# A change to a kernel

A Trainium2 kernel in raw Bass. Each change is traced through the code before it is run; then its result is given, and at the end why.

## The inputs

From the reference program:

~~~python
D_MODEL = 1024
BATCH = 1
SEQ = 256
DEPTH = 2
N_MIXERS = 2
N_HEADS = 4
QK_DIM = D_MODEL // (2 * N_HEADS)
V_DIM = D_MODEL // N_HEADS
CHUNK = 128
GATE_CAP = 15.0
CONV_WIDTH = 3
D_FF = 4 * D_MODEL
EPS = 1e-6
N_MLSTM_LAYERS = (DEPTH + 1) // 2
N_CONV_LAYERS = DEPTH // 2
QK_COLS = N_HEADS * QK_DIM
MLSTM_IN = 2 * QK_COLS + 2 * D_MODEL + 2 * N_HEADS
CONV_IN = 3 * D_MODEL
DEPTH_2 = 1
N_MEM = 256
D_MIX = D_MODEL
RET_WIDTH = D_MIX // 2
RET_HEADS = 4
RET_HEAD_DIM = RET_WIDTH // RET_HEADS
POOL_WIDTH = D_MIX - RET_WIDTH
POOL_WINDOWS = (2, 4, 8, 16)
POOL_GROUP = POOL_WIDTH // len(POOL_WINDOWS)
IN_COLS = 4 * RET_WIDTH + POOL_WIDTH
ROPE_BASE = 10000.0
XA_HEADS = 4
XA_HEAD_DIM = D_MODEL // XA_HEADS
D_FF_2 = ((8 * D_MODEL // 3 + 255) // 256) * 256
_drawn_inputs = setup_inputs
def setup_inputs(seed=0):
    out = dict(first_inputs(seed))
    for name, value in second_inputs(seed + 1).items():
        if name != "x":
            out[name + "_2"] = value
    return out
def setup_inputs(seed=0):
    import zlib
    import numpy as np
    out = dict(_drawn_inputs(seed))
    spreads = {}
    factors = {'mix_norm_g_2': 8.0,
     'ret_gn_g_2': 8.0,
     'pool_scale_2': 3.168,
     'xa_norm_g_2': 8.0,
     'mem_norm_g_2': 8.0,
     'ffn_norm_g_2': 8.0,
     'ffn_conv_b_2': 39.329}
    for name, (base, spread) in spreads.items():
        noise = np.random.default_rng([zlib.crc32(name.encode()), seed]).standard_normal(out[name].shape)
        drawn = base * np.exp(spread * noise) if base else spread * noise
        out[name] = __import__('jax').numpy.asarray(drawn.astype(out[name].dtype))
    for name, factor in factors.items():
        out[name] = (out[name] * factor).astype(out[name].dtype)
    return out
~~~

## The kernel

This version passes the check below. Parts that the changes do not touch are left out, as marked.

~~~python
import math
from contextlib import ExitStack
import numpy as np
import concourse.bass as bass
from concourse import mybir
P = 128
T = 256
TT = T // P
D = 1024
C = D // P
F1 = 4 * D
F2 = ((8 * D // 3 + 255) // 256) * 256
# ... lines 13 to 15 left out
RW = D // 2
RH = RW // NH
XH = D // NH
# ... lines 19 to 22 left out
BLOCKED = -1.0e30
SLAB = 16 * P
HALF = SLAB // 2
RAW = 4
HL = 2
# ... lines 28 to 36 left out
SLAB0, GROUP0, DRAIN = {}, {}, []
# ... lines 38 to 40 left out
    SLAB0[_name], GROUP0[_name] = _s, _g
# ... lines 42 to 55 left out
FC = F2 // P
NORMS = ["pre", "pre", "post", "pre", "post", "pre", "post", "pre", "post", "pre", "pre", "pre", "last"]
def build(nc, xT, memT, pos, weights, wgate, params, poolw, tri, mask, select, decay, freq, recount, out):
# ... lines 59 to 61 left out
    with ctx:
        place = [nc.sbuf_base + (-nc.sbuf_base) % 64]
        def sb(name, shape, dt, at=None):
            size = int(np.prod(shape[1:])) * 4
            if at is None:
                off = place[0]
                place[0] += (size + 31) // 32 * 32
            else:
                off = at[0]
                at[0] += (size + 31) // 32 * 32
            return nc.alloc_sbuf_tensor_at(name, list(shape), dt, offset=off)
        def sem(name):
            return ctx.enter_context(nc.semaphore(name))
        raw = [sb(f"raw{i}", [P, SLAB], f32) for i in range(RAW)]
# ... lines 76 to 78 left out
        xnH = sb("xnH", [P, C, T], f32r)
        xnL = sb("xnL", [P, C, T], f32r)
# ... lines 81 to 84 left out
        ident = sb("ident", [P, P], f32)
        ones = sb("ones", [P, P], f32)
        par = sb("par", [P, NPAR], f32)
# ... lines 88 to 93 stand in the diff
        rmem = sb("rmem", [P, TT], f32)
        scratch = place[0]
        at = [scratch]
        y = sb("y", [P, C, T], f32, at)
        squares = sb("squares", [P, 4, 2, T], f32, at)
        sq = [squares[:, i, :, :] for i in range(4)]
# ... lines 100 to 106 left out
        part = sb("part", [P, T], f32, at)
        at = [scratch]
        mem = sb("mem", [P, C, T], f32, at)
# ... lines 110 to 126 left out
        mixH = sb("mixH", [P, C, T], f32r, at)
        mixL = sb("mixL", [P, C, T], f32r, at)
# ... lines 129 to 134 left out
        trit = sb("trit", [P, P], f32, at)
        maskt = sb("maskt", [P, T], f32, at)
        selt = sb("selt", [NH, NH, P], f32, at)
# ... lines 138 to 144 left out
        mixf = sb("mixf", [P, 2, T], f32, used2)
        wg = sb("wg", [P, C, 2 * NH], f32, at)
# ... lines 147 to 176 left out
        rv = sb("rv", [P, TT, RW], f32, at)
        rsg = sb("rsg", [P, NH, T], f32, at)
# ... lines 179 to 182 left out
        ro = sb("ro", [P, NH, T], f32, at)
# ... lines 184 to 189 left out
        PADW = 16
        upl = [sb(f"upl{i}", [P, 2, PADW + T], f32, at2) for i in range(2)]
# ... lines 192 to 197 stand in the diff
        assert at[0] <= scratch + C * T * 4
        at = [mixer]
# ... lines 200 to 210 left out
        pn = ctx.enter_context(nc.psum_tensor("pn", [P, 512], f32))
        pa = ctx.enter_context(nc.psum_tensor("pa", [P, 512], f32))
        pb = ctx.enter_context(nc.psum_tensor("pb", [P, 512], f32))
        pc = ctx.enter_context(nc.psum_tensor("pc", [P, 512], f32))
        bank_of = (pb, pc, pn, pa)
        s_raw = [sem(f"raw_loaded{i}") for i in range(RAW)]
        s_hi, s_lo = sem("weights_hi"), sem("weights_lo")
        s_slab = sem("slab_done")
        s_half = sem("first_half_done")
        s_first = sem("first_half_loaded")
        s_group = sem("glu_group_done")
# ... lines 222 to 228 stand in the diff
        s_Rs = sem("R_kept")
        s_t, s_xadd, s_xaddV = sem("y_scaled"), sem("x_added_pool"), sem("x_added_dve")
        s_mmH, s_mm = sem("mem_hi"), sem("mem_ready")
        s_dch, s_ach, s_pch = sem("dve_chain"), sem("act_chain"), sem("pool_chain")
        s_mixH, s_mix = sem("mix_hi"), sem("mix_ready")
        s_relu, s_hs, s_hidH, s_hid = sem("relu_ready"), sem("h_squared"), sem("hidden_hi"), sem("hidden_ready")
        s_gates, s_gz, s_gt, s_gcap, s_sp = [sem("g_" + n) for n in ("mm", "z", "tanh", "cap", "softplus")]
        s_wgs, s_cum, s_av, s_avT, s_mrow, s_mT, s_md, s_em = [
            sem("m_" + n) for n in ("wgs", "cum", "av", "avT", "mrow", "mT", "md", "em")]
        s_osig = sem("o_sigmoid")
        s_S, s_darg, s_dexp, s_P, s_num, s_numk = [sem("a_" + n) for n in ("S", "darg", "dexp", "P", "num", "numk")]
        s_hms, s_hr, s_hn, s_hT, s_mixf = [sem("h_" + n) for n in ("ms", "r", "n", "T", "mixf")]
        s_u, s_cv, s_cf = [sem("c_" + n) for n in ("u", "tap", "out")]
        s_pos, s_rc = sem("r_pos"), sem("r_consts")
# ... lines 243 to 248 stand in the diff
        s_xs, s_xneg, s_xe, s_xpn, s_xT, s_xpT, s_xo = [
# ... lines 250 to 256 stand in the diff
            return ap.rearrange("p (a t) -> p a t", a=1).to_broadcast([P, 2, T])
        def slot(g):
            return po[g % 2]
# ... lines 260 to 265 stand in the diff
            if ends[p] == 15:
                return s_slab, s + 1
# ... lines 268 to 271 left out
        @block.sync
        def _(sp):
# ... lines 274 to 292 stand in the diff
                sp.wait_ge(s_lo, s * 2 - 6)
                sp.dma_start(raw[slot_][:, :], weights[s, :, :]).then_inc(s_raw[slot_], 16)
            stop = SLAB0["rq"] // RAW + 1
            with sp.Fori(1, stop) as i:
                for j in range(RAW):
                    load(i * RAW + j, j)
            sp.wait_ge(s_slab, SLAB0["f6"])
            for dst, src in [(decayt[:, :, :], decay), (poolwt[:, :, :], poolw), (recountt[:, :, :], recount)]:
                sp.dma_start(dst, src).then_inc(s_rc, 16)
            with sp.Fori(stop, SLABS // RAW) as i:
                for j in range(RAW):
                    load(i * RAW + j, j)
# ... lines 305 to 311 stand in the diff
        def _(pe):
            def weights_ready(s, half):
# ... lines 314 to 351 left out
            def phase_slab(name, i, aH, aL, by_token=False, ready=None, between={}):
                s, g = SLAB0[name] + i, GROUP0[name] + i
                slot_free(g)
                if by_token:
                    slab_by_token(s, s % HL, slot(g), aH, aL, between)
                else:
                    slab(s, s % HL, slot(g), aH, aL, ready=ready, between=between)
            def fill(n, between={}):
                if n == 4:
                    pe.wait_ge(s_mm, 4)
                phase_slab(f"f{n}", 0, memH, memL, by_token=n >= 4, between=between)
            def norm_sums(n):
                if n:
                    pre, other = kept_before(n)
                    if NORMS[n - 1] == "pre":
                        pe.wait_ge(s_Rs, pre)
                    else:
# ... lines 369 to 381 stand in the diff
                for t in range(TT):
# ... lines 383 to 389 stand in the diff
                    pe.wait_ge(s_md, 1)
                if h >= 2:
# ... lines 392 to 395 left out
                pe.matmul(row[:, 0:T], selt[:, h, :], mrow[0][:, P:P + T], start=True, stop=True).then_inc(s_S, 1)
            def numerator(h):
                pe.wait_ge(s_P, NH)
                pe.wait_ge(s_drain["A"], h + 1)
                if h == 0:
                    pe.wait_ge(s_darg, NH)
                else:
                    pe.wait_ge(s_numk, h)
                pe.matmul(pc[:, 0:VD + 1], prob[h][:, 0:P], vx[:, 0, h, :], start=True, stop=True)
                pe.matmul(pb[:, 0:VD + 1], prob[h][:, P:T], vx[:, 0, h, :], start=True, stop=False)
                pe.matmul(pb[:, 0:VD + 1], prob[h][:, T:T + P], vx[:, 1, h, :], start=False, stop=True)\
                    .then_inc(s_num, 1)
            def turn_head(h):
                pe.wait_ge(s_hn, h + 1)
                if h == 0:
                    pe.wait_ge(s_Rs, 2)
                else:
                    pe.wait_ge(s_mixf, h)
                for e in range(2):
                    for t in range(TT):
                        mm = pe.transpose(pn[:, e * T + t * P:e * T + t * P + P],
                                          hn[h % 2][:, t, e * P:(e + 1) * P], ident[:, :])
                mm.then_inc(s_hT, 1)
            def gates():
                pe.wait_ge(s_wgs, 1)
                for t in range(TT):
                    for k in range(C):
                        mm = pe.matmul(pa[:, t * 8:t * 8 + 8], x[:, k, t * P:(t + 1) * P], wgs[:, k, :], start=k == 0,
# ... lines 424 to 429 stand in the diff
                pe.matmul(pa[:, NH:2 * NH], trit[:, :], softp[:, 1, :], start=True, stop=False)
                pe.matmul(pa[:, NH:2 * NH], ones[:, :], softp[:, 0, :], start=False, stop=True).then_inc(s_cum, 1)
            def turn_a():
                pe.wait_ge(s_av, 1)
                for t in range(TT):
                    mm = pe.transpose(pb[0:NH, t * P:(t + 1) * P], av[:, t, :], ident[:, :])
                mm.then_inc(s_avT, 1)
            def turn_maxima():
                pe.wait_ge(s_mrow, 1)
                pe.wait_ge(s_Rs, 1)
                for t in range(TT):
                    mm = pe.transpose(pn[:, t * NH:(t + 1) * NH], mrow[0][:, P + t * P:P + (t + 1) * P], ident[0:NH, 0:NH])
# ... lines 442 to 446 left out
            pe.wait_ge(s_set, 1)
            phase_slab("qk", 0, xnH, xnL, ready=(s_xn, 0))
            phase_slab("qk", 1, xnH, xnL, between=norm(0))
            phase_slab("qk", 2, xnH, xnL, between={0: gates})
            phase_slab("qk", 3, xnH, xnL, between={6: log_sums})
            phase_slab("v", 0, xnH, xnL, by_token=True, between={1: turn_a})
# ... lines 453 to 464 stand in the diff
                for i in range(4):
                    phase_slab(name, i, mixH, mixL, ready=(s_mix, mix0) if i == 0 else None, between=between if i == 0 else {})
                fillers(names, n_norm)
            def mlp(layer, feed, n_norm, names):
# ... lines 469 to 471 left out
                for j in range(4):
                    phase_slab(up, j, xnH, xnL, ready=(s_xn, 4 * feed) if j == 0 else None,
                               between=norm(n_norm) if j == 1 else {})
# ... lines 475 to 495 left out
            def ret_scores(h):
                pe.wait_ge(s_rqk, 4)
                if h >= 2:
                    pe.wait_ge(s_rs, h - 1)
                bank = pc if h % 2 else pa
                pe.matmul(bank[:, 0:T], rk[:, h, 0:P], rq[:, h, :], start=True, stop=True)
                pe.matmul(bank[:, T:T + P], rk[:, h, P:T], rq[:, h, P:T], start=True, stop=True).then_inc(s_rS, 1)
# ... lines 503 to 525 left out
            def head_squares():
                pe.wait_ge(s_ro, NH)
                for h in range(NH):
                    for t in range(TT):
                        mm = pe.matmul(pn[:, h * TT + t:h * TT + t + 1], rosq[:, h, t * P:(t + 1) * P], ones[:, 0:1],
                                       start=True, stop=True)
                mm.then_inc(s_rsum, 1)
            def head_spread(h):
                pe.wait_ge(s_rdiag, h + 1)
                bank, c = pc if h >= 2 else pa, h % 2 * T
                for t in range(TT):
                    mm = pe.matmul(bank[:, c + t * P:c + (t + 1) * P], ones[:, :], rdiag[h % 2][:, t, :], start=True, stop=True)
                mm.then_inc(s_rR, 1)
# ... lines 539 to 554 stand in the diff
                if h == 0:
                    pe.wait_ge(s_drain["V"], DRAIN[GROUP0["f3"]][1])
                elif h == 1:
                    pe.wait_ge(s_Rs, kept_before(10)[0] + 1)
                else:
                    pe.wait_ge(s_xe, h - 1)
                for t in range(TT):
                    for c in range(2):
                        mm = pe.matmul(bank[:, t * T:(t + 1) * T], xq[h % 2][:, c, t * P:(t + 1) * P], memk[:, 2 * h + c, :],
# ... lines 564 to 622 left out
        def _(act):
            def split(b, i=None, turns=0, halves=(0, 1)):
                if i is None and b >= SLABS:
                    return
                loaded = 16 * (b // RAW + 1)
                for half in halves:
                    if b == 0 and half == 0:
                        act.wait_ge(s_first, 16)
                    else:
                        act.wait_ge(s_raw[b % RAW], loaded if i is None else i * (16 * turns // RAW) + loaded)
                    if b >= HL:
                        act.wait_ge((s_half, s_slab)[half], b - 1 if i is None else i * turns + (b - 1))
                    hs = slice(half * HALF, (half + 1) * HALF)
                    act.activation(wH[b % HL][:, hs], raw[b % RAW][:, hs], ACT.Copy).then_inc(s_hi, 1)
            chain = [0]
            def link(instruction):
# ... lines 639 to 652 stand in the diff
                for c in (2 * p, 2 * p + 1):
                    act.activation(memH[:, c, :], mem[:, c, :], ACT.Identity, scale=col("gmem", c)).then_inc(s_mmH, 1)
                act.activation(sq[p], mem[:, 2 * p:2 * p + 2, :], ACT.Square).then_inc(s_sq, 1)
            def keep_R(n, dst):
                act.wait_ge(s_R, n + 1)
                act.activation(dst, pn[:, 128:128 + T], ACT.Copy).then_inc(s_Rs, 1)
            def group(name, i):
                act.wait_ge(s_slab, SLAB0[name] + i + 1)
# ... lines 661 to 667 left out
            def keep_y(psum, g, gain):
                act.activation(squares[:, g, :, :], psum[:, :, 0:T], ACT.Square).then_inc(s_sq, 1)
                for e in range(2):
                    if isinstance(g, int):
                        dst, by = y[:, 2 * g + e, :], col(gain, 2 * g + e)
                    else:
                        dst, by = y[:, bass.ts(g * 2 + e, 1), :], par[:, bass.ts(g * 2 + (PCOL[gain] + e), 1)]
                    k = act.activation(dst, psum[:, e, 0:T], ACT.Identity, scale=by)
                k.then_inc(s_drain["A"], 1)
# ... lines 677 to 682 stand in the diff
            feed_pair(1, "g00", (s_x[1], 16))
            split(0, halves=(1,))
            feed_pair(2, "g00", (s_x[2], 16))
# ... lines 686 to 709 left out
            def keep_numerator(h):
                act.wait_ge(s_num, h + 1)
                if h:
                    act.wait_ge(s_numk, h)
                if h >= 2:
                    act.wait_ge(s_hn, h - 1)
                for t, bank in enumerate((pc, pb)):
                    act.activation(num[h % 2][:, t, :], bank[:, 0:VD + 1], ACT.Copy)
                    k = act.activation(junk[:, :], bank[:, 0:VD], ACT.Square, accum_out=ssq[:, h, t:t + 1])
                    if t == 0:
                        link(k)
                k.then_inc(s_numk, 1)
# ... lines 722 to 731 left out
            split(v0 + 4)
            keep_vx(2)
            decays(2)
# ... lines 735 to 763 stand in the diff
                    split(nxt)
# ... lines 765 to 773 stand in the diff
            def mlp(layer, gain, n_norm):
                up, down = f"up{layer}", f"down{layer}"
                s0 = SLAB0[up]
                d0 = DRAIN[GROUP0[up]][1]
                def square(n, i=None):
# ... lines 779 to 781 left out
                    act.activation(hsq[n % 2][:, :, :], hrelu[n % 2][:, :, :], ACT.Square).then_inc(s_hs, 1)
                    act.wait_ge(s_hs, at(16 * layer + n + 1))
                    dst = hH[:, 2 * n:2 * n + 2, :] if i is None else hH[:, bass.ts(i * 4 + n, 2), :]
# ... lines 785 to 799 left out
                s0 = SLAB0[down]
                with act.Fori(0, 2) as i:
# ... lines 802 to 811 stand in the diff
            boundary("f1", 1, "g10")
            c0 = SLAB0["cin"]
# ... lines 814 to 845 left out
            def keep_o(h):
                act.wait_ge(s_rO, h + 1)
                act.activation(ro[:, h, :], bank_of[h][:, 0:T], ACT.Copy)
                act.activation(rosq[:, h, :], bank_of[h][:, 0:T], ACT.Square).then_inc(s_ro, 1)
# ... lines 850 to 860 left out
            u0 = SLAB0["ru"]
# ... lines 862 to 867 left out
            for h in range(NH):
                keep_o(h)
            split(u0 + 6)
# ... lines 871 to 879 stand in the diff
                split(SLAB0["out2"] + i + 2)
                feed_pair(i, "gxa", residual("out2")(i))
# ... lines 882 to 941 left out
            def behind(n, i=None):
# ... lines 943 to 947 left out
                else:
                    m = n // 2
                    act.wait_ge(s_fh, at(m + 1, 2))
                    dst = hH[:, 2 * m:2 * m + 2, :] if i is None else hH[:, bass.ts(i * 2 + m, 2), :]
                    act.activation(dst, cval[:, :, :], ACT.Copy).then_inc(s_fH, 1)
# ... lines 953 to 958 left out
            with act.Fori(0, (FT // 2 - 2) // 4) as i:
                for j in range(4):
# ... lines 961 to 966 stand in the diff
                split(s)
# ... lines 968 to 976 stand in the diff
            def link(instruction):
                chain[0] += 1
                instruction.then_inc(s_dch, 1)
                dve.wait_ge(s_dch, chain[0])
            def split(b, i=None, turns=0, halves=(0, 1)):
                if i is None and b >= SLABS:
                    return
                for half in halves:
                    hs = slice(half * HALF, (half + 1) * HALF)
# ... lines 986 to 998 stand in the diff
                    k = dve.scalar_tensor_tensor(xnL[:, c, :], x[:, c, :], col(gain, c), xnH[:, c, :].bitcast(f32),
                                                 ALU.mult, ALU.subtract)
                k.then_inc(s_xn, 1)
# ... lines 1002 to 1007 left out
            def mean_square(n):
                dve.wait_ge(s_sum, n + 1)
                dve.tensor_scalar(ms[:, :], pn[:, 0:TT], 1.0 / D, EPS, ALU.mult, ALU.add).then_inc(s_ms, 1)
            def diagonal(n):
                r = rmem if n == 1 else rtok
                dve.wait_ge(s_r, n + 1)
                for t in range(TT):
                    k = dve.tensor_scalar(diag[:, t, :], ident[:, :], r[:, t:t + 1], None, ALU.mult)
                k.then_inc(s_diag, 1)
# ... lines 1017 to 1023 left out
            def mix_lo(src, pair, n):
                dve.wait_ge(s_mixH, n + 1)
                dve.tensor_tensor(mixL[:, 2 * pair:2 * pair + 2, :], src, mixH[:, 2 * pair:2 * pair + 2, :].bitcast(f32),
                                  ALU.subtract).then_inc(s_mix, 1)
# ... lines 1028 to 1031 left out
            dve.memset(vx[:, :, :, VD:VD + 1], 1.0).then_inc(s_set, 1)
            dve.wait_ge(s_par, 16)
            feed_pair(0, 0, "g00")
            split(0, halves=(0,))
            feed_pair(0, 1, "g00")
            split(0, halves=(1,))
# ... lines 1038 to 1050 stand in the diff
            split(3)
            dve.wait_ge(s_gates, 1)
# ... lines 1053 to 1109 left out
            def gated(h):
                dve.wait_ge(s_hT, h + 1)
                dve.wait_ge(s_osig, h + 1)
                if h:
                    dve.wait_ge(s_mix, h)
                for e in range(2):
                    k = dve.scalar_tensor_tensor(mixf[:, e, :], pn[:, e * T:(e + 1) * T], col("ghn", 2 * h + e),
                                                 sigo[:, 2 * h + e, :], ALU.mult, ALU.mult)
                k.then_inc(s_mixf, 1)
            def keep_o(i):
                keep("o", i, sigo[:, 2 * i:2 * i + 2, :])
            def fill_keys(h):
# ... lines 1122 to 1127 stand in the diff
                .then_inc(s_md, 1)
            probabilities(0)
# ... lines 1130 to 1137 left out
            split(8, halves=(1,))
            exponents(3)
            probabilities(3)
# ... lines 1141 to 1169 stand in the diff
                split(nxt, halves=(0,))
                mean_square(n)
                split(nxt, halves=(1,))
                diagonal(n)
# ... lines 1174 to 1189 stand in the diff
                for i in range(3):
                    split(SLAB0[name] + i + 2)
            def norm_and_split(n, s):
# ... lines 1193 to 1196 left out
                dve.wait_ge(s_Rs, kept_before(n)[0] + 1)
# ... lines 1198 to 1285 left out
            def decayed(h):
                dve.wait_ge(s_rS, h + 1)
                dve.wait_ge(s_rc, 48)
                bank = pc if h % 2 else pa
                dve.tensor_tensor(rs[h][:, 0:T], bank[:, 0:T], decayt[:, h, :], ALU.mult)
                dve.tensor_tensor(rs[h][:, T:T + P], bank[:, T:T + P], decayt[:, h, 0:P], ALU.mult).then_inc(s_rs, 1)
            def ret_diagonal(h):
                if h >= 2:
                    dve.wait_ge(s_rR, h - 1)
# ... lines 1295 to 1321 stand in the diff
            keep("rg", 0, rsg[:, 0:2, :])
            split(u0 + 6, halves=(1,))
            dve.wait_ge(s_rsum, 1)
            dve.tensor_scalar(rms8[:, :, :], pn[:, 0:NH * TT].rearrange("p (h t) -> p h t", h=NH), 1.0 / RH, EPS, ALU.mult,
                              ALU.add).then_inc(s_rms, 1)
            mix_lo(yret[:, :, :], 1, 9)
# ... lines 1328 to 1339 stand in the diff
                    .then_inc(s_drain["V"], 1)
            for i in range(4):
                residual("out2", i)
# ... lines 1343 to 1430 left out
            for s in range(s0 + 2, SLABS + 2):
                split(s)
                for p in range(4):
                    if (44 * (p + 1) - 1) // 16 == s - 2 - s0:
                        dve.wait_ge(*group_done(p))
                        xs = x[:, 2 * p:2 * p + 2, :]
# ... lines 1437 to 1447 stand in the diff
            def link(instruction):
                chain[0] += 1
                instruction.then_inc(s_pch, 1)
                pool.wait_ge(s_pch, chain[0])
            def add_squares(n):
# ... lines 1453 to 1462 stand in the diff
                pool.tensor_tensor(r[:, :], ms[:, :], minus_half[:, 0:TT], ALU.pow).then_inc(s_r, 1)
            def norm(n):
                add_squares(n)
                factor(n)
            def add_to_x(n):
                for p in (1, 3):
                    pool.wait_ge(s_t, 4 * n + p + 1)
                    xs = x[:, 2 * p:2 * p + 2, :]
# ... lines 1471 to 1536 left out
            def product(m, i=None):
# ... lines 1538 to 1544 left out
                pool.tensor_tensor(hL[:, hs, :], cval[:, :, :], hH[:, hs, :].bitcast(f32), ALU.subtract).then_inc(s_f, 1)
            product(0)
            with pool.Fori(0, (FT // 4 - 1) // 2) as i:
# ... lines 1548 to 1553 stand in the diff
    return a.reshape(-1, P, SLAB)
def _stream(w):
# ... lines 1556 to 1567 left out
    rqk, rv, rg, ru = i2[:, :2 * RW], i2[:, 2 * RW:3 * RW], i2[:, 3 * RW:4 * RW], i2[:, 4 * RW:]
    wo2 = f["w_out_2"][0]
    gate, val = (_slabs(a) for a in np.split(f["ffn_w_up_2"][0], 2, axis=1))
    weights = cat([
        _slabs(q), _slabs(k), _slabs(vv), _slabs(o),
        _slabs(f["w_out_mlstm"][0]), fill_v[0:1], fill_k[0:1], _slabs(f["w_mlp_up"][0]), _slabs(f["w_mlp_down"][0]),
        fill_k[1:2], cin, _slabs(f["w_out_conv"][0]), fill_v[1:2], fill_k[2:3],
        _slabs(f["w_mlp_up"][1]), _slabs(f["w_mlp_down"][1]), fill_v[2:3], fill_k[3:4],
        _slabs(rqk), _slabs(ru), _slabs(rv), _slabs(rg),
# ... lines 1577 to 1591 left out
    tri = np.stack([(s <= l[:, :P]).astype(np.float32), np.eye(P, dtype=np.float32)])
    mask = np.where(s <= l, 0.0, BLOCKED).astype(np.float32)
    select = np.zeros((NH, NH, P), np.float32)
    for h in range(NH):
        select[h, h] = 1.0
# ... lines 1597 to 1608 left out
def kernel(**inputs):
# ... lines 1610 to 1613 left out
    for name, a in _lay_out(inputs).items():
        a = np.ascontiguousarray(a)
        arrays[f"in_{name}"] = a
        args.append(nc.dram_tensor(f"in_{name}", a.shape, mybir.dt.from_np(a.dtype), kind="ExternalInput").ap())
    args.append(nc.dram_tensor("out", (P, C, T), mybir.dt.float32, kind="ExternalOutput").ap())
# ... lines 1619 to 1621 left out
~~~

## The check

Each version is built for the chip and then run in the instruction-level simulator with its race detector on. The run must end, and the outputs must be finite and agree with the reference within bounds. A version can fail by a data race, a semaphore race, a deadlock, NaN or inf, wrong values, a read of memory that it has not written, or a refusal by the build. The simulator fills memory that was never written with NaN and refuses most reads of bytes that still belong to an earlier tile. The race detector takes semaphore waits and drains, with what follows from them, as order. Queue order serves between TensorE's matmuls and transposes, except in the row-tile case below; on another engine it does not order a compute instruction's write after an earlier compute instruction's read, whatever the distance. It also counts as data races, when nothing orders them, two engines on one PSUM bank and 32-partition quadrant, reads included; two matmuls from different row tiles of one tiling mode into one bank and quadrant; and two Pool instructions in which different Q7 cores both read or both write the same 16 partitions, the cores being counted from each operand's start partition. A wait on an engine's compute instruction covers its earlier compute instructions. Most reads of SBUF or PSUM bytes last written under another tensor's name are refused, padding included.

## Change 1, to the kernel above

~~~diff
--- before.py
+++ after.py
@@ -88,6 +88,7 @@
         Rs = sb("Rs", [P, T], f32)
         Rm = sb("Rm", [P, T], f32)
         diag = sb("diag", [P, TT, P], f32)
+        warm = sb("warm", [P, 1], f32)
         ms = sb("ms", [P, TT], f32)
         minus_half = sb("minus_half", [P, 2 * NH], f32)
         rtok = sb("rtok", [P, TT], f32)
@@ -192,6 +193,7 @@
         sl = [sb(f"sl{i}", [P, PADW + T], f32, at2) for i in range(2)]
         assert at2[0] <= hidden_end, at2
         pooled, yret = ropc, rops
+        ret_y = (yret, pooled)
         at = [scratch]
         rs = [sb(f"rs{i}", [P, T + P], f32, at) for i in range(NH)]
         rdiag = [sb(f"rdiag{i}", [P, TT, P], f32, at) for i in range(2)]
@@ -222,7 +224,7 @@
         s_drain = {"A": sem("drained_act"), "V": sem("drained_dve")}
         s_par, s_cst, s_mem = sem("params_loaded"), sem("consts_loaded"), sem("mem_loaded")
         s_x = [sem(f"x_loaded{i}") for i in range(4)]
-        s_set = sem("constants_set")
+        s_set, s_causal = sem("constants_set"), sem("masks_loaded")
         s_xnH, s_xn = sem("xn_hi"), sem("xn_ready")
         s_sq, s_sqa = sem("squares"), sem("squares_added")
         s_sum, s_ms, s_r, s_diag, s_R = sem("sumsq"), sem("mean_sq"), sem("r_ready"), sem("diag_ready"), sem("R_done")
@@ -243,6 +245,7 @@
         s_trig, s_trigd = sem("r_angle"), sem("r_trig")
         s_rot, s_ropc, s_rops, s_rqk = [sem("r_" + n) for n in ("rot", "cos", "sin", "qk")]
         s_rS, s_rs, s_rO, s_ro = [sem("r_" + n) for n in ("S", "s", "O", "o")]
+        s_rscaled = sem("r_scaled")
         s_rsg, s_rsum, s_rms, s_rr, s_rdiag, s_rR, s_ry = [
             sem("r_" + n) for n in ("silu", "sum", "ms", "r", "diag", "R", "y")]
         s_pool, s_pw, s_pf = [sem("p_" + n) for n in ("pooled", "mm", "out")]
@@ -250,7 +253,8 @@
             sem("x_" + n) for n in ("s", "neg", "exp", "norm", "T", "pT", "o")]
         s_fa, s_fc, s_fcd, s_fs, s_fh, s_fH, s_f = [
             sem("f_" + n) for n in ("a", "tap", "conv", "silu", "h", "hi", "ready")]
-        s_outv, s_out = sem("out_ready"), sem("stored")
+        s_gained = sem("output_gained")
+        s_outv, s_outp, s_out = sem("out_ready_dve"), sem("out_ready_pool"), sem("stored")
         def col(name, i=0, n=1):
             return par[:, PCOL[name] + i:PCOL[name] + i + n]
         def over_pair(ap):
@@ -260,6 +264,9 @@
         def kept_before(norm):
             pre = sum(k == "pre" for k in NORMS[:norm])
             return pre, norm - pre
+        def squares_added(norm):
+            pre, other = kept_before(norm)
+            return 4 * pre + 3 * other
         def group_done(p):
             ends = [(2 * FC * (q + 1) - 1) % 16 for q in range(p + 1)]
             s = SLAB0["fdown"] + (2 * FC * (p + 1) - 1) // 16
@@ -274,19 +281,18 @@
             sp.dma_start(x[:, 0:2, :], xT[:, 0:2, :]).then_inc(s_x[0], 16)
             sp.dma_start(par[:, :], params).then_inc(s_par, 16)
             sp.dma_start(raw[0][:, 0:HALF], weights[0, :, 0:HALF]).then_inc(s_first, 16)
-            for p in range(1, 4):
+            sp.dma_start(x[:, 2:4, :], xT[:, 2:4, :]).then_inc(s_x[1], 16)
+            sp.dma_start(raw[0][:, HALF:], weights[0, :, HALF:]).then_inc(s_raw[0], 16)
+            for p in range(2, 4):
                 sp.dma_start(x[:, 2 * p:2 * p + 2, :], xT[:, 2 * p:2 * p + 2, :]).then_inc(s_x[p], 16)
-            for s in range(RAW):
-                first = HALF if s == 0 else 0
-                sp.dma_start(raw[s][:, first:], weights[s, :, first:]).then_inc(s_raw[s], 16)
-                if s == 0:
-                    for k, (dst, src) in enumerate([(ident[:, :], tri[1, :, :]), (wg[:, :, :], wgate), (trit[:, :], tri[0, :, :]),
-                                     (maskt[:, :], mask), (selt[:, :, :], select)]):
-                        sp.dma_start(dst, src).then_inc(s_cst, 16)
-                        if k == 0:
-                            sp.wait_ge(s_cst, 16)
-                    sp.wait_ge(s_cst, 80)
-                    sp.dma_start(mem[:, :, :], memT).then_inc(s_mem, 16)
+            sp.dma_start(raw[1][:, :], weights[1, :, :]).then_inc(s_raw[1], 16)
+            for dst, src in [(ident[:, :], tri[1, :, :]), (wg[:, :, :], wgate)]:
+                sp.dma_start(dst, src).then_inc(s_cst, 16)
+            sp.dma_start(raw[2][:, :], weights[2, :, :]).then_inc(s_raw[2], 16)
+            for dst, src in [(trit[:, :], tri[0, :, :]), (maskt[:, :], mask), (selt[:, :, :], select)]:
+                sp.dma_start(dst, src).then_inc(s_causal, 16)
+            sp.dma_start(raw[3][:, :], weights[3, :, :]).then_inc(s_raw[3], 16)
+            sp.dma_start(mem[:, :, :], memT).then_inc(s_mem, 16)
             for dst, src in [(posi[:, :], pos.partition_broadcast(P)), (freqt[:, :], freq)]:
                 sp.dma_start(dst, src).then_inc(s_pos, 16)
             def load(s, slot_):
@@ -305,7 +311,10 @@
             for s in range(SLABS // RAW * RAW, SLABS):
                 load(s, s % RAW)
             for p in range(4):
-                sp.wait_ge(s_outv, p + 1)
+                if p < 3:
+                    sp.wait_ge(s_outv, p + 1)
+                else:
+                    sp.wait_ge(s_outp, 1)
                 sp.dma_start(out[:, 2 * p:2 * p + 2, :], y[:, 2 * p:2 * p + 2, :]).then_inc(s_out, 16)
             sp.wait_ge(s_out, 64)
         @block.tensor
@@ -369,13 +378,15 @@
                         pe.wait_ge(s_t, 4 * other)
                 if n == 1:
                     pe.wait_ge(s_darg, NH)
-                pe.wait_ge(s_sqa, 3 * n + 3)
+                pe.wait_ge(s_sqa, squares_added(n + 1))
                 pe.wait_ge(s_sq, 4 * n + 4)
                 for t in range(TT):
                     tc = slice(t * P, t * P + P)
-                    squared = [sq[0][:, 0, tc], sq[3][:, 0, tc], sq[3][:, 1, tc]]
-                    for k, part in enumerate(squared):
-                        mm = pe.matmul(pn[:, t:t + 1], part, ones[:, 0:1], start=k == 0, stop=k == 2)
+                    squared = [sq[0][:, 0, tc], sq[3][:, 0, tc]]
+                    if NORMS[n] != "pre":
+                        squared.append(sq[3][:, 1, tc])
+                    for k, chunk in enumerate(squared):
+                        mm = pe.matmul(pn[:, t:t + 1], chunk, ones[:, 0:1], start=k == 0, stop=k == len(squared) - 1)
                 mm.then_inc(s_sum, 1)
             def norm_spread(n):
                 pe.wait_ge(s_diag, n + 1)
@@ -383,7 +394,7 @@
                     mm = pe.matmul(pn[:, 128 + t * P:128 + (t + 1) * P], ones[:, :], diag[:, t, :], start=True, stop=True)
                 mm.then_inc(s_R, 1)
             def norm(n):
-                return {0: lambda: norm_sums(n), 3: lambda: norm_spread(n)}
+                return {1: lambda: norm_sums(n), 4: lambda: norm_spread(n)}
             def scores(h):
                 bank, row = (pc, pn) if h % 2 else (pa, pb)
                 if h == 1:
@@ -424,6 +435,7 @@
                                        stop=k == C - 1)
                 mm.then_inc(s_gates, 1)
             def log_sums():
+                pe.wait_ge(s_causal, 48)
                 pe.wait_ge(s_sp, 1)
                 pe.wait_ge(s_gz, 1)
                 pe.matmul(pa[:, 0:NH], trit[:, :], softp[:, 0, :], start=True, stop=True)
@@ -453,12 +465,14 @@
             phase_slab("v", 1, xnH, xnL, by_token=True, between={2: first_scores, 4: turn_maxima, 6: lambda: scores(1)})
             phase_slab("v", 2, xnH, xnL, by_token=True, between={4: lambda: scores(2)})
             phase_slab("v", 3, xnH, xnL, by_token=True, between={1: lambda: scores(3)})
-            phase_slab("o", 0, xnH, xnL, between={0: lambda: norm_sums(1), 4: lambda: norm_spread(1), 6: lambda: numerator(0)})
-            phase_slab("o", 1, xnH, xnL, between={3: lambda: numerator(1)})
-            phase_slab("o", 2, xnH, xnL, between={0: lambda: numerator(2), 3: lambda: turn_head(0), 7: lambda: numerator(3)})
-            phase_slab("o", 3, xnH, xnL, between={2: lambda: turn_head(1), 5: lambda: turn_head(2), 7: lambda: turn_head(3)})
+            phase_slab("o", 0, xnH, xnL, between={0: lambda: numerator(0), 1: lambda: norm_sums(1), 4: lambda: norm_spread(1),
+                                                  5: lambda: numerator(1)})
+            phase_slab("o", 1, xnH, xnL, between={1: lambda: turn_head(0), 2: lambda: numerator(2), 5: lambda: turn_head(1),
+                                                  6: lambda: numerator(3)})
+            phase_slab("o", 2, xnH, xnL, between={4: lambda: turn_head(2)})
+            phase_slab("o", 3, xnH, xnL, between={5: lambda: turn_head(3)})
             def fillers(names, n_norm):
-                fill(names[0], {1: lambda: norm_sums(n_norm), 6: lambda: norm_spread(n_norm)})
+                fill(names[0], {1: lambda: norm_sums(n_norm), 5: lambda: norm_spread(n_norm)})
                 for n in names[1:]:
                     fill(n)
             def out_phase(name, mix0, names, n_norm, between={}):
@@ -539,16 +553,15 @@
             for i in range(4):
                 phase_slab("rq", i, xnH, xnL, ready=(s_xn, 16) if i == 0 else None, between=norm(9) if i == 1 else {})
             phase_slab("ru", 0, xnH, xnL)
-            phase_slab("ru", 1, xnH, xnL, between={0: lambda: ret_scores(0), 4: lambda: ret_scores(1)})
-            phase_slab("rv", 0, xnH, xnL, by_token=True, between={0: lambda: ret_scores(2), 4: lambda: ret_scores(3)})
+            phase_slab("ru", 1, xnH, xnL, between={3: lambda: ret_scores(0), 5: lambda: ret_scores(1)})
+            phase_slab("rv", 0, xnH, xnL, by_token=True, between={1: lambda: ret_scores(2), 4: lambda: ret_scores(3)})
             phase_slab("rv", 1, xnH, xnL, by_token=True, between={5: lambda: pool_product(0)})
             phase_slab("rg", 0, xnH, xnL, between={2: lambda: ret_values(0), 3: lambda: ret_values(1), 4: lambda: ret_values(2),
                                                    5: lambda: ret_values(3)})
             phase_slab("rg", 1, xnH, xnL, between={0: lambda: pool_product(1), 1: head_squares, 5: lambda: head_spread(0),
-                                                   6: lambda: head_spread(1), 7: lambda: head_spread(2)})
+                                                   6: lambda: (head_spread(1), head_spread(2)), 7: lambda: head_spread(3)})
             for i in range(4):
-                phase_slab("out2", i, mixH, mixL, ready=(s_mix, 8) if i == 0 else None,
-                           between={0: lambda: head_spread(3)} if i == 0 else {})
+                phase_slab("out2", i, mixH, mixL, ready=(s_mix, 8) if i == 0 else None)
             def xa_scores(h):
                 pe.wait_ge(s_drain["V"], DRAIN[GROUP0["wq"] + h][1])
                 bank = pn if h % 2 else pa
@@ -639,14 +652,15 @@
                 chain[0] += 1
                 instruction.then_inc(s_ach, 1)
                 act.wait_ge(s_ach, chain[0])
-            def feed_pair(p, gain, ready):
+            def feed_hi(p, gain, ready):
                 act.wait_ge(*ready)
                 for c in (2 * p, 2 * p + 1):
                     act.activation(xnH[:, c, :], x[:, c, :], ACT.Identity, scale=col(gain, c)).then_inc(s_xnH, 1)
+            def feed_squares(p):
                 act.activation(sq[p], x[:, 2 * p:2 * p + 2, :], ACT.Square).then_inc(s_sq, 1)
-            def feed(gain, ready):
-                for p in range(4):
-                    feed_pair(p, gain, ready(p))
+            def feed_pair(p, gain, ready):
+                feed_hi(p, gain, ready)
+                feed_squares(p)
             def mem_pair(p):
                 act.wait_ge(s_mem, 16)
                 act.wait_ge(s_sum, 1)
@@ -677,6 +691,8 @@
             def mix_hi(src, pair, done):
                 act.wait_ge(*done)
                 act.activation(mixH[:, 2 * pair:2 * pair + 2, :], src, ACT.Copy).then_inc(s_mixH, 1)
+            act.wait_ge(s_set, 1)
+            act.activation(warm[:, :], ones[:, 0:1], ACT.Square)
             act.wait_ge(s_par, 16)
             feed_pair(0, "g00", (s_x[0], 16))
             split(0, halves=(0,))
@@ -735,29 +751,31 @@
             decays(3)
             split(v0 + 5)
             keep_vx(3)
+            keep_numerator(0)
             split(v0 + 6, halves=(0,))
             keep_R(1, Rm[:, :])
+            keep_numerator(1)
             split(v0 + 6, halves=(1,))
-            keep_numerator(0)
             gate_o(0)
-            keep_numerator(1)
-            split(v0 + 7)
+            keep_numerator(2)
+            split(v0 + 7, halves=(0,))
+            mix_hi(mixf[:, :, :], 0, (s_mixf, 1))
+            keep_numerator(3)
+            split(v0 + 7, halves=(1,))
             gate_o(1)
-            keep_numerator(2)
-            split(v0 + 8, halves=(0,))
-            mix_hi(mixf[:, :, :], 0, (s_mixf, 1))
-            split(v0 + 8, halves=(1,))
-            keep_numerator(3)
+            mix_hi(mixf[:, :, :], 1, (s_mixf, 2))
+            split(v0 + 8)
             gate_o(2)
-            mix_hi(mixf[:, :, :], 1, (s_mixf, 2))
-            split(v0 + 9)
             mix_hi(mixf[:, :, :], 2, (s_mixf, 3))
+            split(v0 + 9, halves=(0,))
             gate_o(3)
+            split(v0 + 9, halves=(1,))
             mix_hi(mixf[:, :, :], 3, (s_mixf, 4))
             def out_phase(name, gain):
                 for i in range(4):
+                    split(SLAB0[name] + i + 2, halves=(0,))
                     keep_y(group(name, i), i, gain)
-                    split(SLAB0[name] + i + 2)
+                    split(SLAB0[name] + i + 2, halves=(1,))
             def boundary(filler, post, gain, value=None):
                 nxt = SLAB0[filler] + 2
                 if value is not None:
@@ -765,9 +783,12 @@
                     fill_values(value)
                     nxt += 1
                 for p in range(4):
-                    feed_pair(p, gain, (s_xadd if p % 2 else s_xaddV, 2 * post + p // 2 + 1))
+                    feed_hi(p, gain, (s_xadd if p % 2 else s_xaddV, 2 * post + p // 2 + 1))
                     if p == 1:
                         split(nxt, halves=(0,))
+                    if p:
+                        feed_squares(p - 1)
+                feed_squares(3)
                 split(nxt, halves=(1,))
             def fill_values(h):
                 keep_values(f"f{4 + h}", 0, lambda t: memv[:, t, h * XH:(h + 1) * XH], rmem, 2)
@@ -802,10 +823,11 @@
                     for j in range(2):
                         for kk in range(4):
                             b = s0 + 4 * j + kk
+                            split(b + 2, i, 8, halves=(0,))
                             if kk == 3:
                                 act.wait_ge(s_slab, i * 8 + (b + 1))
                                 keep_y(slot(GROUP0[down] + j), i * 2 + j, gain)
-                            split(b + 2, i, 8)
+                            split(b + 2, i, 8, halves=(1,))
             out_phase("out0", "g01")
             boundary("f4", 0, "g02", 0)
             mlp(0, "g03", 3)
@@ -871,9 +893,9 @@
             silu_g(0)
             pool_out(1)
             split(u0 + 7)
-            mix_hi(yret[:, :, :], 2, (s_ry, 1))
+            mix_hi(ret_y[0][:, :, :], 2, (s_ry, 1))
             silu_g(1)
-            mix_hi(yret[:, :, :], 3, (s_ry, 2))
+            mix_hi(ret_y[1][:, :, :], 3, (s_ry, 2))
             def residual(name):
                 return lambda p: (s_drain["V"], DRAIN[GROUP0[name] + p][1])
             for i in range(4):
@@ -961,6 +983,11 @@
                     split(s0 + 4 + j, i, 4)
                     behind(1 + j, i)
                     taps(2 + j, i)
+            def last_squares(p):
+                feed_squares(p)
+                for c in (2 * p, 2 * p + 1):
+                    k = act.activation(y[:, c, :], x[:, c, :], ACT.Identity, scale=col("gfin", c))
+                k.then_inc(s_gained, 1)
             s0 = SLAB0["fdown"]
             behind(FT // 2 - 1)
             for s in range(s0 + 2, SLABS):
@@ -968,9 +995,10 @@
                 for p in range(4):
                     if (44 * (p + 1) - 1) // 16 == s - 2 - s0:
                         act.wait_ge(s_drain["V"], DRAIN[GROUP0["fdown"] + p][1])
-                        act.activation(sq[p], x[:, 2 * p:2 * p + 2, :], ACT.Square).then_inc(s_sq, 1)
+                        last_squares(p)
             act.wait_ge(s_drain["V"], DRAIN[GROUP0["fdown"] + 3][1])
-            act.activation(sq[3], x[:, 6:8, :], ACT.Square).then_inc(s_sq, 1)
+            last_squares(3)
+            keep_R(12, Rs[:, :])
         @block.vector
         def _(dve):
             chain = [0]
@@ -986,13 +1014,6 @@
                     dve.wait_ge(s_hi, 2 * b + half + 1 if i is None else i * (2 * turns) + (2 * b + half + 1))
                     dve.tensor_tensor(wL[b % HL][:, hs], raw[b % RAW][:, hs], wH[b % HL][:, hs].bitcast(f32), ALU.subtract)\
                         .then_inc(s_lo, 1)
-            def feed(n, gain):
-                for c in range(C):
-                    dve.wait_ge(s_xnH, C * n + c + 1)
-                    k = dve.scalar_tensor_tensor(xnL[:, c, :], x[:, c, :], col(gain, c), xnH[:, c, :].bitcast(f32),
-                                                 ALU.mult, ALU.subtract)
-                    if c % 2:
-                        k.then_inc(s_xn, 1)
             def feed_pair(n, p, gain):
                 for c in (2 * p, 2 * p + 1):
                     dve.wait_ge(s_xnH, C * n + c + 1)
@@ -1038,13 +1059,13 @@
             feed_pair(0, 2, "g00")
             feed_pair(0, 3, "g00")
             split(1)
-            dve.wait_ge(s_cst, 80)
+            mean_square(0)
+            split(2, halves=(0,))
+            dve.wait_ge(s_cst, 32)
+            diagonal(0)
             dve.tensor_tensor(wgs[:, :, :], wg[:, :, :],
                               col("g00", 0, C).rearrange("p (c o) -> p c o", o=1).to_broadcast([P, C, 2 * NH]), ALU.mult)\
                 .then_inc(s_wgs, 1)
-            mean_square(0)
-            split(2, halves=(0,))
-            diagonal(0)
             split(2, halves=(1,))
             dve.wait_ge(s_Rs, 1)
             keep("qk", 0, qT[:, 0:2, :])
@@ -1122,6 +1143,7 @@
                 dve.wait_ge(s_Rs, 2)
                 keep(f"f{h}", 0, memk[:, 2 * h:2 * h + 2, :], Rm[:, :])
             split(6)
+            dve.wait_ge(s_causal, 48)
             exponents(0)
             dve.wait_ge(s_mT, 1)
             dve.tensor_tensor(mdiff[:, :, :], nb[:, :, :], pn[:, 0:TT * NH].rearrange("p (t h) -> p t h", t=TT), ALU.subtract)\
@@ -1141,29 +1163,30 @@
             mean_square(1)
             split(9)
             diagonal(1)
+            normalise(0)
             keep_o(0)
             split(10, halves=(0,))
-            normalise(0)
+            gated(0)
+            normalise(1)
             split(10, halves=(1,))
+            mix_lo(mixf[:, :, :], 0, 0)
             keep_o(1)
-            normalise(1)
-            split(11)
-            gated(0)
-            mix_lo(mixf[:, :, :], 0, 0)
+            gated(1)
             normalise(2)
+            split(11, halves=(0,))
+            mix_lo(mixf[:, :, :], 1, 1)
+            normalise(3)
+            split(11, halves=(1,))
             keep_o(2)
+            gated(2)
             split(12, halves=(0,))
-            gated(1)
-            mix_lo(mixf[:, :, :], 1, 1)
+            mix_lo(mixf[:, :, :], 2, 2)
             split(12, halves=(1,))
-            normalise(3)
-            gated(2)
-            mix_lo(mixf[:, :, :], 2, 2)
+            keep_o(3)
             split(13, halves=(0,))
-            keep_o(3)
             gated(3)
+            split(13, halves=(1,))
             mix_lo(mixf[:, :, :], 3, 3)
-            split(13, halves=(1,))
             def boundary(n, post, filler, feeds, gain, key):
                 nxt = SLAB0[filler] + 1
                 two = nxt == SLAB0[f"f{key}"]
@@ -1174,16 +1197,24 @@
                 if two:
                     split(nxt + 1, halves=(0,))
                 dve.wait_ge(s_R, n + 1)
-                for p in range(4):
+                def scale(p):
                     ys = y[:, 2 * p:2 * p + 2, :]
                     dve.tensor_tensor(ys, ys, over_pair(pn[:, 128:128 + T]), ALU.mult).then_inc(s_t, 1)
-                    if p % 2:
-                        dve.wait_ge(s_t, 4 * post + p)
-                        xs, ys = x[:, 2 * p - 2:2 * p, :], y[:, 2 * p - 2:2 * p, :]
-                        dve.tensor_tensor(xs, xs, ys, ALU.add).then_inc(s_xaddV, 1)
+                def add(p):
+                    dve.wait_ge(s_t, 4 * post + p + 1)
+                    xs, ys = x[:, 2 * p:2 * p + 2, :], y[:, 2 * p:2 * p + 2, :]
+                    dve.tensor_tensor(xs, xs, ys, ALU.add).then_inc(s_xaddV, 1)
+                scale(0)
+                add(0)
+                scale(1)
+                scale(2)
+                feed_pair(feeds, 0, gain)
+                scale(3)
+                add(2)
                 if two:
                     split(nxt + 1, halves=(1,))
-                feed(feeds, gain)
+                for p in (1, 2, 3):
+                    feed_pair(feeds, p, gain)
                 fill_keys(key)
                 split(nxt + 2 if two else nxt + 1)
             def out_phase(name):
@@ -1295,27 +1326,32 @@
                 for t in range(TT):
                     k = dve.tensor_scalar(rdiag[h % 2][:, t, :], ident[:, :], rr8[:, h, t:t + 1], None, ALU.mult)
                 k.then_inc(s_rdiag, 1)
-            def ret_out(hp):
+            def ret_scaled(hp):
                 bank = pc if hp else pa
                 dve.wait_ge(s_rR, 2 * hp + 2)
                 for e in range(2):
                     k = dve.scalar_tensor_tensor(ro[:, 2 * hp + e, :], ro[:, 2 * hp + e, :], col("gret", 2 * hp + e),
                                                  bank[:, e * T:(e + 1) * T], ALU.mult, ALU.mult)
-                link(k)
+                k.then_inc(s_rscaled, 1)
+            def ret_out(hp):
+                dve.wait_ge(s_rscaled, hp + 1)
                 dve.wait_ge(s_rsg, hp + 1)
-                dve.wait_ge(s_mix, 9 + hp + 1)
-                dve.tensor_tensor(yret[:, :, :], ro[:, 2 * hp:2 * hp + 2, :], rsg[:, 2 * hp:2 * hp + 2, :], ALU.mult)\
+                if hp == 0:
+                    dve.wait_ge(s_mix, 10)
+                dve.tensor_tensor(ret_y[hp][:, :, :], ro[:, 2 * hp:2 * hp + 2, :], rsg[:, 2 * hp:2 * hp + 2, :], ALU.mult)\
                     .then_inc(s_ry, 1)
             u0 = SLAB0["ru"]
             split(u0 + 2)
             keep("ru", 0, upl[0][:, :, PADW:])
-            split(u0 + 3)
+            split(u0 + 3, halves=(0,))
+            decayed(0)
+            split(u0 + 3, halves=(1,))
+            decayed(1)
             keep("ru", 1, upl[1][:, :, PADW:])
-            decayed(0)
-            decayed(1)
-            split(u0 + 4)
+            split(u0 + 4, halves=(0,))
             decayed(2)
             decayed(3)
+            split(u0 + 4, halves=(1,))
             split(u0 + 5)
             split(u0 + 6, halves=(0,))
             mix_lo(yret[:, :, :], 0, 8)
@@ -1328,12 +1364,15 @@
             dve.wait_ge(s_rr, 1)
             for h in range(NH):
                 ret_diagonal(h)
+            ret_scaled(0)
             ret_out(0)
+            ret_scaled(1)
             keep("rg", 1, rsg[:, 2:4, :])
-            mix_lo(yret[:, :, :], 2, 10)
+            mix_lo(ret_y[0][:, :, :], 2, 10)
             ret_out(1)
-            mix_lo(yret[:, :, :], 3, 11)
-            split(u0 + 7)
+            split(u0 + 7, halves=(0,))
+            mix_lo(ret_y[1][:, :, :], 3, 11)
+            split(u0 + 7, halves=(1,))
             def residual(name, i):
                 psum = group(name, i)
                 dve.tensor_tensor(x[:, 2 * i:2 * i + 2, :], x[:, 2 * i:2 * i + 2, :], psum[:, :, 0:T], ALU.add)\
@@ -1437,11 +1476,11 @@
                         dve.tensor_tensor(xs, xs, slot(GROUP0["fdown"] + p)[:, :, 0:T], ALU.add).then_inc(s_drain["V"], 1)
             mean_square(12)
             diagonal(12)
-            dve.wait_ge(s_R, 13)
-            for c in range(C):
-                k = dve.scalar_tensor_tensor(y[:, c, :], x[:, c, :], col("gfin", c), pn[:, 128:128 + T], ALU.mult, ALU.mult)
-                if c % 2:
-                    k.then_inc(s_outv, 1)
+            dve.wait_ge(s_Rs, kept_before(13)[0] + 1)
+            for p in range(3):
+                dve.wait_ge(s_gained, p + 1)
+                ys = y[:, 2 * p:2 * p + 2, :]
+                dve.tensor_tensor(ys, ys, over_pair(Rs[:, :]), ALU.mult).then_inc(s_outv, 1)
         @block.gpsimd
         def _(pool):
             chain = [0]
@@ -1453,10 +1492,13 @@
                 for p in (1, 2):
                     pool.wait_ge(s_sq, 4 * n + p + 1)
                     if p == 2:
-                        pool.wait_ge(s_sqa, 3 * n + 1)
+                        pool.wait_ge(s_sqa, squares_added(n) + 1)
                     pool.tensor_tensor(sq[0], sq[0], sq[p], ALU.add).then_inc(s_sqa, 1)
-                pool.wait_ge(s_sqa, 3 * n + 2)
+                pool.wait_ge(s_sqa, squares_added(n) + 2)
                 pool.tensor_tensor(sq[0][:, 0, :], sq[0][:, 0, :], sq[0][:, 1, :], ALU.add).then_inc(s_sqa, 1)
+                if NORMS[n] == "pre":
+                    pool.wait_ge(s_sq, 4 * n + 4)
+                    pool.tensor_tensor(sq[3][:, 0, :], sq[3][:, 0, :], sq[3][:, 1, :], ALU.add).then_inc(s_sqa, 1)
             def factor(n):
                 r = rmem if n == 1 else rtok
                 pool.wait_ge(s_ms, n + 1)
@@ -1548,6 +1590,9 @@
                 for j in range(2):
                     product(1 + j, i)
             norm(12)
+            pool.wait_ge(s_Rs, kept_before(13)[0] + 1)
+            pool.wait_ge(s_gained, 4)
+            pool.tensor_tensor(y[:, 6:8, :], y[:, 6:8, :], over_pair(Rs[:, :]), ALU.mult).then_inc(s_outp, 1)
 def _slabs(w, by=8):
     k, n = w.shape
     a = w.reshape(k // (by * P), by, P, n // 256, 256).transpose(3, 0, 2, 1, 4)
~~~

### Trace

1. Hunks in order.
- `warm` [P,1] and alias `ret_y = (yret, pooled)`.
- Semaphores `s_causal`, `s_rscaled`, `s_gained`, `s_outp`; helper `squares_added`.
- Load order: constants split over `s_cst` (2 DMAs) and `s_causal` (3).
- Output DMA 3 waits on `s_outp`.
- PE: `norm_sums` reads two or three chunks; the `between` positions move.
- ACT: `feed_pair` is split, and the numerator, gate and out-phase orders move; `last_squares` writes `y`, and `keep_R(12, Rs)` is added.
- DVE: `feed` removed; the head order, `boundary`, and `ret_scaled`/`ret_out` change; the final product reads `Rs`.
- Pool: a fourth squares add for "pre" norms; the last `y` pair.

2. `warm`. ACT waits `s_set` 1, then reads `ones`. The visible increment is DVE's `vx` memset, and PE already relies on it for `ones`. The memset of `ones` is left out. `warm` is written once and never read; it costs 32 bytes.

3. Loads. `raw[0]`'s second half still gives `s_raw[0]` 16. DVE waits `s_cst` 32, the full sum of two DMAs, before `diagonal(0)` reads `ident` and before `wgs` reads `wg`. Does anything now read a mask too soon? `trit`: `log_sums` waits `s_causal` 48. `selt`: `scores` follows `log_sums` on PE, behind the same wait. `maskt`: DVE waits 48 before `exponents(0)`; other readers, if any, are in left-out lines. The transposes use `ident` through `s_av`, downstream of the `s_wgs` gates. `mem` needs `s_mem` 16, unchanged.

4. `s_sqa` arithmetic. `squares_added(n)` is 4·pre + 3·other. Norms 0 and 1 are "pre": 4, then 8. Norm 2 is "post": 11. Norm 12: before it 8·4+4·3 = 44, after it 47. Pool adds three, and a fourth exactly when `NORMS[n] == "pre"`; PE appends `sq[3][:,1]` exactly when it is not. The fourth add waits `s_sq` 4n+4, and PE waits the total before reading `sq[3][:,0]`. Nothing is double counted. The next ACT write of `sq[3]` comes behind `s_sum` or a later R, hence after Pool's read.

5. The first slabs. DVE does `mean_square(0)`, the first half of split 2, then `diagonal(0)`. `norm_sums(0)` sits in qk slab 1 at 1, whose weights DVE split earlier; the spread is at 4. Split 2's first half needs only slab 0 half done, so no cycle arises. `gates` waits `s_wgs`, set before split 2's second half, which needs slab 0 done.

6. The o phase, slabs 8 to 11. At slab 8 step 0 `numerator(0)` waits `s_P` 4, `s_drain` A 1 and `s_darg` 4; ACT's `keep_numerator(0)` follows `split(9)` and `keep_vx(3)`, neither of which needs it. ACT's `split(10)` half 0 wants `s_half` 9, past `norm_sums(1)` at step 1. `keep_R(1)` wants the spread at 4, fed by `diagonal(1)`, after DVE's `split(9)`. `numerator(1)` at 5 wants `s_numk` 1. It runs through.

7. Slab 9. `turn_head(0)` wants `s_hn` 1 and `s_Rs` 2: both come first. `numerator(2)` wants `s_numk` 2, already given. `keep_numerator(2)` wants `s_hn` 1. ACT's `mix_hi` 0 wants `gated(0)`, which wants `s_osig` 1 from `gate_o(0)`, earlier on ACT. `turn_head(1)` at 5 wants `s_hn` 2 and `s_mixf` 1; `normalise(1)` directly follows `gated(0)`. `numerator(3)` wants `s_numk` 3. `split(11)` half 1 then wants slab 9 done.

8. Slabs 10 and 11. `turn_head(2)` wants `s_hn` 3 and `s_mixf` 2; `gated(1)` waits `s_mix` 1 and `s_osig` 2, both available. ACT's `split(12)` half 1 wants slab 10 done, which no longer waits on ACT. For head 3, DVE's split 13 half 0 precedes `gated(3)` and ACT's does so too. `gate_o(3)` precedes ACT's half 1, matching DVE. No cycle.

9. Do buffers collide there? `mixf` is rewritten behind `s_mix` h. `hn[0]` is rewritten by `normalise(2)` after `gated(0)` waited `s_hT` 1; `hn[1]` after `s_hT` 2. `junk` and `num` are guarded by `s_numk` h and `s_hn` h-1. `pn` passes from norm 1 to `turn_head(0)` by `s_Rs` 2. Whether `num` shares bytes with the norm 1 squares stands in left-out allocations, so no finding rests on it.

10. `boundary`. `add(0)` waits `s_t` 4·post+1 and raises `s_xaddV` to 2·post+1, which ACT's pair 0 wants. DVE's `feed_pair(feeds, 0)` waits `s_xnH`, reached without scale 3. `add(2)` gives 2·post+2. Pool takes pairs 1 and 3 on `s_t`. Pairs still raise `s_xn` in order 0 to 3. ACT's squares remain in order 0,1,2,3, each after its own `x` wait. The next `norm_sums` waits `s_t` 4·other before touching `pn`.

11. Out and down phases. ACT's half 0 of slab b waits only slab b-2's half; the `keep_y` after it waits that same slab whole. PE's slab needs a half written two turns earlier. No deadlock.

12. Retention. `decayed(0)` now precedes split u0+3's second half; `ret_scores(0)` and `(1)` need only `s_rqk`. `ret_scores(3)` at 4 wants `s_rs` 2, already done. `head_spread(3)` at step 7 of slab u0+5 wants `s_rdiag` 4; `ret_diagonal(3)` wants `s_rR` 2, from step 6. ACT's `pool_out(1)` precedes its `split(u0+7)`, so DVE's `mix_lo(...,1,9)` is served.

13. May `ret_out(1)` overwrite `pooled`? PE reads it in `pool_product(1)` at rg slab 1 step 0. `ret_scaled(1)` waits `s_rR` 4, raised by the later `head_spread(3)`. A wait on an engine's compute instruction covers its earlier compute instructions, so the read is over. `ret_out(1)` is further behind `s_rscaled` 2. `yret` in `ret_out(0)` waits `s_mix` 10, covering its last `mix_lo`. The in-place `ro` is read only after `s_rscaled`. Shapes of `ropc`/`rops` are left out.

14. The tail. FDOWN pairs end at slabs 2, 5, 8 and 10: the ACT loop covers 0..8 and pair 3 is explicit, so `s_gained` reaches 4. Each `y` pair is written after `s_drain`, and `rs`/`rdiag` bytes under `y` (8192 in all) are long dead. Are FFN tensors there? Those allocations are left out; the printed reset is `at = [mixer]`. `keep_R(12, Rs)` raises `s_Rs` from 8 to 9, and both consumers wait `kept_before(13)[0] + 1` = 9. Pool reads `Rs` and `y`, both SBUF; the Trainium skill's PSUM page bars Pool from PSUM, and no PSUM operand appears. DVE owns pairs 0 to 2, Pool pair 3; SP waits 1, 2, 3 of `s_outv` and 1 of `s_outp`.

15. Removed `feed` on ACT and DVE has no printed caller left. Four more semaphores stay below the 256 on the core, of which some are reserved.

16. No printed line yields a fault. The riskiest new access is `ret_out(1)` over `pooled`, closed by `dve.wait_ge(s_rR, 2 * hp + 2)`; the remaining doubt lies in unseen aliasing and mask readers. The forecast is a pass.

Verdict before the run: it passes the check (chance of passing: 80 in 100).

### Result

The version passed the check.

## Why change 1 passed

A near version failed with a data race:

~~~text
PsumBankConflict: PSUM bank conflict (core 0): DVE READ(pn) and the earlier Activation READ(pn) both use PSUM bank 4, partitions 0-31, and nothing orders them: the earlier instruction is Activation instruction #730 and engine DVE is only synchronized with Activation instructions through #727.
Prior Instruction I-8453 : ACT Activation wait:S[R_done]>=13 out=[dt.float32@Rs_67_set:[[256, 128], [1, 256]]] in=[dt.float32@pn_set+128:[[512, 128], [1, 256]], 0, 1, 0] func=ActivationFunctionType.Copy  update:S[R_kept]++1
[cut]
~~~

From that version to this one:

~~~diff
--- before.py
+++ after.py
@@ -1477,9 +1477,9 @@
             mean_square(12)
             diagonal(12)
-            dve.wait_ge(s_R, 13)
+            dve.wait_ge(s_Rs, kept_before(13)[0] + 1)
             for p in range(3):
                 dve.wait_ge(s_gained, p + 1)
                 ys = y[:, 2 * p:2 * p + 2, :]
-                dve.tensor_tensor(ys, ys, over_pair(pn[:, 128:128 + T]), ALU.mult).then_inc(s_outv, 1)
+                dve.tensor_tensor(ys, ys, over_pair(Rs[:, :]), ALU.mult).then_inc(s_outv, 1)
         @block.gpsimd
         def _(pool):
~~~

The easiest place to break was the output tail. ACT's new `keep_R(12, Rs[:, :])` waits `s_R` for 13 and reads `pn[:, 128:128 + T]`. DVE also needs that factor, and Pool takes it from SBUF.

In this version DVE first executes `dve.wait_ge(s_Rs, kept_before(13)[0] + 1)`. `NORMS` holds eight "pre" entries, so the value is 9, and the increment that reaches it sits on the ACT copy itself. DVE then multiplies by `over_pair(Rs[:, :])`, so it no longer opens `pn`. Pool waits for the same 9.

The near version waited `s_R` for 13, which releases ACT and DVE together, and read `pn[:, 128:128 + T]` in the product. Its message names Activation instruction #730, waiting `S[R_done]>=13` and writing `Rs`, against a DVE read of `pn`, with DVE synchronized only through #727. The DVE instruction is not printed; it is likely one of the three final products. Its `s_gained` wait covers `last_squares`, not the later copy.

The deciding rule is that two engines may not use one PSUM bank and 32-partition quadrant unordered, reads included. The message, the check and the Trainium skill's PSUM page agree.

The trace in hindsight. The forecast was right. Step 14 decided the tail: it counted `s_Rs` from 8 to 9 and had both consumers wait for 9. It did not name the danger that this wait removes, two engines reading `pn` at once, and step 16 ranked `ret_out(1)` over `pooled` as the riskiest access instead. That access is closed as step 13 says, by `s_rR` 4 behind `pool_product(1)`.

The aliasing questions left open in steps 9 and 14 and the unseen mask readers of step 3 rested on left-out lines. The pass settles them for the simulator only; a chip run is not run.

To carry over. When a change adds a copy of a PSUM value on one engine, check that no other engine still reads that bank on the same producer semaphore; each later reader should be ordered behind the copy, as here by a wait on the copy's own increment.
